# Four-layer transformer trunk: two FFNs and one attention block per layer

A Trainium2 kernel in raw Bass, and a series of changes to it. Each change is traced through the code, then its result is given.

The kernel runs four layers, each an FFN, an attention block (stick-breaking, differential or forgetting, chosen by `KINDS`) and a second FFN, with a norm before each part and at the end. Weights arrive as chunks in a 3-slot `raw` buffer; ACT copies each into a 6-slot `w_hi` ring, DVE writes the remainder to `w_lo`, and PE forms the projections from three products of high and low parts. PE accumulates block outputs in the four banks of `acc` and uses the four banks of `work` for projections, scores and small reductions, which ACT and DVE read out. Each engine follows its own unrolled program, in which ACT, DVE and PE run the middle FFN steps in a `Fori` loop. All order between engines comes from counted semaphores such as `lo_ready`, `qk_ready` and `acc_ready`.

## The inputs

The reference program's inputs, by name, type and shape:

~~~text
x: float32 [1, 256, 1024]
norm_g: float32 [4, 3, 1024]
final_g: float32 [1024]
ffn_w_gate: float32 [4, 2, 1024, 2816]
ffn_w_up: float32 [4, 2, 1024, 2816]
ffn_w_down: float32 [4, 2, 2816, 1024]
w_qkv: float32 [4, 1024, 3072]
w_o: float32 [4, 1024, 1024]
diff_lambda: float32 [1, 4, 128]
diff_subln_g: float32 [1, 256]
fox_w_f: float32 [1, 1024, 8]
fox_b_f: float32 [1, 8]
~~~

## The kernel

This version passes the check below. Parts that the changes do not touch are left out, as marked.

~~~python
import math
from contextlib import ExitStack
import numpy as np
import concourse.bass as bass
from concourse import mybir
F32 = mybir.dt.float32
F32R = mybir.dt.float32r
ALU = mybir.AluOpType
ACT = mybir.ActivationFunctionType
AX_X = mybir.AxisListType.X
P = 128
D, T, FF, DEPTH = 1024, 256, 2816, 4
HD = 128
DT = D // P
TB = T // P
COLS = 256
CHUNK = DT * COLS
UNITS = FF // COLS
PAIRS = D // COLS
FFN_CHUNKS = 3 * UNITS
ATT_CHUNKS = 4 * PAIRS
CHUNKS = DEPTH * (2 * FFN_CHUNKS + ATT_CHUNKS)
FFN_TILES = 2 * UNITS
NORMS = 3 * DEPTH + 1
NORM_AT = 5
RAW = 3
RING = 6
SCALE = HD ** -0.5
EPS = 1e-6
NEG = -1e30
TRI = T + P
ROWS = slice(0, P), slice(P, TRI)
STICK, DIFF, FOX = range(3)
KINDS = [i % 3 for i in range(DEPTH)]
ROT = 32
LAM_INIT = 0.8 - 0.6 * math.exp(-0.3 * KINDS.index(DIFF))
C_ONES, C_IDENT, C_LATER, C_CUM = 0, 128, 256, 384
C_STRICT_T, C_CAUSAL, C_COS, C_SIN, C_ROT = 640, 1024, 1408, 1664, 1920
C_END = 1952
ATT_ORDER = ([("v", j) for j in range(PAIRS)] + [("q", 0), ("k", 0), ("q", 1), ("k", 1)]
             + [x for j in range(2, PAIRS) for x in (("q", j), ("k", j), ("o", j - 2))]
             + [("o", PAIRS - 2), ("o", PAIRS - 1)])
FFN_ORDER = ([("gate", 0), ("up", 0)] + [x for u in range(1, UNITS) for x in (("gate", u), ("up", u), ("down", u - 1))]
             + [("down", UNITS - 1)])
def constants():
    c = np.zeros((P, C_END), np.float32)
    a = np.arange(P)
    c[:, C_ONES:C_ONES + P] = 1.0
    c[:, C_IDENT:C_IDENT + P] = np.eye(P)
    c[:, C_LATER:C_LATER + P] = a[:, None] >= a[None, :]
    c[:, C_CUM:C_CUM + P] = a[:, None] <= a[None, :]
    c[:, C_CUM + P:C_CUM + 2 * P] = 1.0
# ... lines 53 to 67 left out
def phases():
    out, chunk, ffn = [], 0, 0
    for layer in range(DEPTH):
        for part in range(3):
            att = part == 1
            out.append((layer, 3 * layer + part, chunk, att, layer if att else ffn))
            chunk += ATT_CHUNKS if att else FFN_CHUNKS
            ffn += not att
    return out
def trunk(nc, stream, x_in, gains, consts, lam_in, subln_in, wf_in, bf_in, out):
    with ExitStack() as ctx:
        def sb(name, shape, dt=F32):
            return ctx.enter_context(nc.sbuf_tensor(name, shape, dt))
        def sem(name):
            return ctx.enter_context(nc.semaphore(name))
# ... lines 83 to 117 left out
        acc = ctx.enter_context(nc.psum_tensor("acc", [P, 4, 512], F32))
        work = ctx.enter_context(nc.psum_tensor("work", [P, 4, 512], F32))
# ... lines 120 to 176 left out
        def proj(w, c):
            return w[:, c % RING, :].rearrange("p (k n) -> p k n", k=DT)
        def down(w, c):
            return w[:, c % RING, :].rearrange("p (k n) -> p k n", k=2)
        def acc_tile(d):
            return acc[:, d // 2, (d % 2) * T:(d % 2 + 1) * T]
        def ffn_steps(run, c0):
            def first(s):
                return c0 + max(0, 3 * s - 1)
            run(0, first(0), 0)
            run(1, first(1), 0)
            yield (UNITS - 3) // 2, lambda turn: (run(2, first(2), turn), run(3, first(3), turn))
            run(UNITS - 1, first(UNITS - 1), 0)
        def slot_free(eng, c, turn=0):
# ... lines 191 to 195 left out
            if (what, j) in (("down", UNITS - 1), ("o", PAIRS - 1)):
                eng.wait_ge(acc_ready, DT * (n + 1))
            elif what == "gate":
                eng.wait_ge(gate_used, no * UNITS + j + 1 + turn * 2)
            elif what == "up":
                eng.wait_ge(gu_psum, no * FFN_TILES + 2 * j + 2 + turn * 4)
            elif what == "down":
                eng.wait_ge(down_used, no * (UNITS - 1) + j + 1 + turn * 2)
            elif what == "v":
                eng.wait_ge(v_psum, layer * PAIRS + j + 1)
            elif what == "o":
                eng.wait_ge(out_used, layer * (PAIRS - 1) + j + 1)
            else:
                eng.wait_ge(qk_psum, 2 * (layer * PAIRS + j) + (what == "k") + 1)
        block = ctx.enter_context(nc.Block())
        @block.sync
        def _(sp):
            def load(c, chunk):
                sp.dma_start(raw[:, c % RAW, :], stream[chunk]).then_inc(raw_loaded[c % RAW], 16)
# ... lines 215 to 233 left out
        def _(pool):
            nc.gpsimd.memset(half_neg[:], -0.5).then_inc(const_ready, 1)
            pool.wait_ge(const_ready, 1)
            for n in range(NORMS):
                pool.wait_ge(mean_ready, n + 1)
                nc.gpsimd.tensor_tensor(r_col[:], mean[:], half_neg[:], ALU.pow).then_inc(r_col_ready, 1)
        @block.scalar
        def _(act):
            split = [0]
            own = [0]
            def own_step():
                own[0] += 1
                act.wait_ge(act_step, own[0])
            def hi(c, turn=0):
                act.wait_ge(raw_loaded[c % RAW], 16 * (c // RAW + 1) + turn * (16 * RING // RAW))
                slot_free(act, c, turn)
                nc.scalar.activation(w_hi[:, c % RING, :], raw[:, c % RAW, :], ACT.Copy).then_inc(hi_ready, 1)
            def split_to(c):
                while split[0] <= min(c, CHUNKS - 1):
                    hi(split[0])
                    split[0] += 1
            def ffn(layer, n, c0, _, f):
                split_to(c0 + 4)
                def step(s, c, turn):
                    t0 = f * FFN_TILES + 2 * s
                    def split_next(k):
                        if 2 <= s < UNITS - 1:
                            hi(c + 3 + k, turn)
                        else:
                            split_to(c + 3 + k if s else c + 4)
                    for k in range(2):
                        t = t0 + k
                        if k == 0 or s < UNITS - 1:
                            split_next(k)
                        act.wait_ge(gu_scaled, t + 1 + turn * 4)
                        nc.scalar.activation(silu_sb[t % 2], gu_sb[t % 2][:, 0, :], ACT.Silu).then_inc(silu_ready, 1)
                        if k == 1 and s < UNITS - 1:
                            split_next(2)
                        act.wait_ge(h_ready, t + 1 + turn * 4)
                        if k == 0 and s >= 2:
                            act.wait_ge(down_used, f * (UNITS - 1) + s - 1 + turn * 2)
                        nc.scalar.activation(m_hi[:, t % 4, :], h_sb[t % 2], ACT.Copy).then_inc(h_hi_ready, 1)
                for turns, body in ffn_steps(step, c0):
                    with act.Fori(0, turns) as turn:
                        body(turn)
                    split[0] = c0 + 3 * (UNITS - 2) - 1 + RING
                split_to(c0 + FFN_CHUNKS + 2)
            def attention(layer, n, c0, _, kind):
                first = layer * PAIRS
                kind = KINDS[layer]
                for c in range(PAIRS):
                    split_to(c0 + c + 3)
                    act.wait_ge(v_psum, first + c + 1)
                    if c == 0:
                        act.wait_ge(r_col_ready, n + 1)
# ... lines 289 to 302 left out
                def weights(b):
                    if kind == STICK:
                        act.wait_ge(logw_ready, KINDS[:layer].count(STICK) * PAIRS + b - first + 1)
                        nc.scalar.activation(w_t[:], s_b, ACT.Exp).then_inc(w_ready, 1)
                    else:
                        maps = 1 if kind == DIFF else 2
                        act.wait_ge(mixed_psum, b + 1)
                        nc.scalar.activation(w_t[:, 0:maps], attn[:, 0:maps], ACT.Copy).then_inc(w_ready, 1)
                def mix(b):
                    act.wait_ge(pv_psum, b + 1)
                    slot = 2 * (b % 2)
                    if kind != DIFF:
                        nc.scalar.activation(m_hi[:, slot:slot + 2, :], halves(work[:, 0, :]),
                                             ACT.Copy).then_inc(mix_hi_ready, 1)
                        return
                    nc.scalar.activation(head_out, work[:, 0, :], ACT.Copy)
                    nc.scalar.activation(scratch[:, 2, 0:2 * T], work[:, 0, :], ACT.Square).then_inc(osq_ready, 1)
                def sub_norm(b):
                    act.wait_ge(ovar_ready, b - first + 1)
                    nc.scalar.activation(scratch[:, 2, 0:T], scratch[:, 2, 0:T], ACT.Ln).then_inc(act_step, 1)
                    own_step()
                    nc.scalar.activation(scratch[:, 2, 0:T], scratch[:, 2, 0:T], ACT.Exp, scale=-0.5).then_inc(or_ready, 1)
                def sub_norm_split(b):
                    slot = 2 * (b % 2)
                    act.wait_ge(on_ready, b - first + 1)
                    for h in range(2):
                        ins = nc.scalar.activation(m_hi[:, slot + h, :], head_out[:, h * T:(h + 1) * T],
                                                   ACT.Identity, scale=subln_s[:, h:h + 1])
                    ins.then_inc(mix_hi_ready, 1)
# ... lines 332 to 364 left out
            def gains_and_squares(n):
                for d in range(DT):
                    if n:
                        act.wait_ge(x_updated, DT * (n - 1) + d + 1)
                    if n < NORMS - 1:
                        nc.scalar.activation(xg_hi[:, d, :], x[:, d, :], ACT.Identity,
                                             scale=gain[:, n, d:d + 1]).then_inc(xg_hi_ready, 1)
                    if d % 2:
                        nc.scalar.activation(squares[:, d - 1:d + 1, :], x[:, d - 1:d + 1, :],
                                             ACT.Square).then_inc(squares_ready, 1)
            act.wait_ge(gain_loaded, 16)
            act.wait_ge(x_loaded, 16)
# ... lines 377 to 381 left out
        def _(dve):
            split = [0]
            own = [0]
            def done(ins):
                own[0] += 1
                ins.then_inc(dve_step, 1)
                dve.wait_ge(dve_step, own[0])
            def lo(c, turn=0):
                dve.wait_ge(hi_ready, c + 1 + turn * RING)
                nc.vector.tensor_tensor(w_lo[:, c % RING, :], raw[:, c % RAW, :], w_hi[:, c % RING, :].bitcast(F32),
                                        ALU.subtract).then_inc(lo_ready, 1)
            def split_to(c):
                while split[0] <= min(c, CHUNKS - 1):
                    lo(split[0])
                    split[0] += 1
            def norm_mean(n):
                dve.wait_ge(var_ready, n + 1)
                nc.vector.tensor_scalar(mean[:], acc[:, 0, 0:TB], 1.0 / D, EPS, ALU.mult, ALU.add).then_inc(mean_ready, 1)
            def norm_diag(n):
                if n == 0:
                    dve.wait_ge(const_loaded, 16 * 5)
                dve.wait_ge(r_col_ready, n + 1)
                for tb in range(TB):
                    ins = nc.vector.tensor_scalar(r_diag[:, tb * P:(tb + 1) * P], ident, r_col[:, tb:tb + 1], None,
                                                  ALU.mult)
                ins.then_inc(r_diag_ready, 1)
            def norm_row(n):
                dve.wait_ge(r_row_psum, n + 1)
                nc.vector.tensor_copy(r_row[:], acc[:, 1, 0:T]).then_inc(r_row_ready, 1)
            def ffn(layer, n, c0, _, f):
# ... lines 412 to 418 left out
                def step(s, c, turn):
                    t0 = f * FFN_TILES + 2 * s
                    def split_next(k):
                        if 2 <= s < UNITS - 1:
                            lo(c + 3 + k, turn)
                        else:
                            split_to(c + 3 + k if s else c + 4)
                    for k in range(2):
                        t = t0 + k
                        dve.wait_ge(gu_psum, t + 1 + turn * 4)
                        nc.vector.tensor_tensor(gu_sb[t % 2], halves(work[:, t % 4, :]), both(r_row[:]),
                                                ALU.mult).then_inc(gu_scaled, 1)
                        if k == 0 or s < UNITS - 1:
                            split_next(2 * k)
                        dve.wait_ge(silu_ready, t + 1 + turn * 4)
                        nc.vector.tensor_tensor(h_sb[t % 2], silu_sb[t % 2], gu_sb[t % 2][:, 1, :],
                                                ALU.mult).then_inc(h_ready, 1)
                        if k == 0 and s < UNITS - 1:
                            split_next(1)
                        dve.wait_ge(h_hi_ready, t + 1 + turn * 4)
                        nc.vector.tensor_tensor(m_lo[:, t % 4, :], h_sb[t % 2], m_hi[:, t % 4, :].bitcast(F32),
                                                ALU.subtract).then_inc(h_split, 1)
                for turns, body in ffn_steps(step, c0):
                    with dve.Fori(0, turns) as turn:
                        body(turn)
                    split[0] = c0 + 3 * (UNITS - 2) - 1 + RING
                split_to(c0 + FFN_CHUNKS + 1)
            def attention(layer, n, c0, _, kind):
                kind = KINDS[layer]
                first = layer * PAIRS
                split_to(c0 + 2)
                norm_mean(n)
                norm_diag(n)
                split_to(c0 + 3)
                norm_row(n)
                split_to(c0 + 4)
                if kind == DIFF:
                    lp = lam_q[:].rearrange("p (a b) -> p a b", b=2)
                    nc.vector.tensor_tensor(lam_p[:], lp[:, :, 0], lp[:, :, 1], ALU.mult).then_inc(lam_in_ready, 1)
                    nc.vector.tensor_scalar(subln_s[:], subln[:], 1.0 - LAM_INIT, None, ALU.mult)
                    dve.wait_ge(lam_exp, 1)
                    done(nc.vector.tensor_tensor(lam[:, 0:1], lam_e[:, 0:1], lam_e[:, 1:2], ALU.subtract))
                    done(nc.vector.tensor_scalar(lam[:, 1:2], lam[:, 0:1], LAM_INIT, None, ALU.add))
                if kind == FOX:
                    dve.wait_ge(f_psum, 1)
                    for tb in range(TB):
                        ins = nc.vector.scalar_tensor_tensor(
                            out=fg[:, 0, tb, :], in0=work[:, 3, tb * 8:(tb + 1) * 8], scalar=r_col[:, tb:tb + 1],
                            in1=bf[:], op0=ALU.mult, op1=ALU.add)
                    ins.then_inc(f_ready, 1)
                    dve.wait_ge(f_ln, 1)
# ... lines 470 to 472 left out
                dve.wait_ge(r_row_ready, n + 1)
                def forget_cums():
                    dve.wait_ge(cum_psum, 1)
                    nc.vector.tensor_copy(flat(cum_col[:]), work[:, 3, 0:2 * 8])
                    for head in range(2 * PAIRS):
                        for tb in range(TB):
                            ins = nc.vector.tensor_scalar(lf_wide[:, head, tb, :], ones, fg[:, 3, tb, head:head + 1],
                                                          None, ALU.mult)
                    ins.then_inc(lf_wide_ready, 1)
                def forget_bias():
                    for pair in range(PAIRS):
                        dve.wait_ge(bias_psum, pair + 1)
                        for h in range(2):
                            bank = work[:, (2 + pair) % 4, h * T:(h + 1) * T]
                            head = 2 * pair + h
                            nc.vector.tensor_tensor(wide[:, head, 0:P], causal[:, 0:P], bank[:, 0:P], ALU.subtract)
                            ins = nc.vector.tensor_tensor(wide[:, head, P:TRI], causal[:, P:TRI], bank, ALU.subtract)
                        ins.then_inc(bias_ready, 1)
                    dve.wait_ge(bias_ready, PAIRS)
                def scale_qk(dst, bank, count, scale):
                    dve.wait_ge(qk_psum, count)
                    nc.vector.scalar_tensor_tensor(out=dst[:], in0=halves(work[:, bank, :]), scalar=scale,
                                                   in1=both(r_row[:]), op0=ALU.mult,
                                                   op1=ALU.mult).then_inc(rope_in if kind == DIFF else qk_ready, 1)
                def rotate(dst, bank, k):
                    turned = wide[0:ROT, 0:2, 0:T]
                    dve.wait_ge(rope_psum, k)
                    nc.vector.tensor_tensor(dst[0:ROT], dst[0:ROT], both(cos), ALU.mult)
                    done(nc.vector.tensor_tensor(turned, halves(work[0:ROT, bank, :]), both(sin), ALU.mult))
                    nc.vector.tensor_tensor(dst[0:ROT], dst[0:ROT], turned, ALU.add).then_inc(qk_ready, 1)
                def log_weights(b):
                    dve.wait_ge(mixed_psum, b + 1)
                    nc.vector.tensor_tensor(s_b, s_a, attn, ALU.subtract).then_inc(logw_ready, 1)
                def mix(b):
                    slot = 2 * (b % 2)
                    dve.wait_ge(mix_hi_ready, b + 1)
                    nc.vector.tensor_tensor(m_lo[:, slot:slot + 2, :], halves(work[:, 0, :]),
                                            m_hi[:, slot:slot + 2, :].bitcast(F32),
                                            ALU.subtract).then_inc(mix_ready, 1)
                def sub_norm_mean(b):
                    dve.wait_ge(ovar_psum, b - first + 1)
                    nc.vector.tensor_scalar(scratch[:, 2, 0:T], work[:, 1, 0:T], 1.0 / COLS, EPS, ALU.mult,
                                            ALU.add).then_inc(ovar_ready, 1)
                def sub_norm(b):
                    dve.wait_ge(or_ready, b - first + 1)
                    nc.vector.tensor_tensor(halves(head_out), halves(head_out), both(scratch[:, 2, 0:T]),
                                            ALU.mult).then_inc(on_ready, 1)
                def sub_norm_split(b):
                    slot = 2 * (b % 2)
                    dve.wait_ge(mix_hi_ready, b + 1)
                    for h in range(2):
                        ins = nc.vector.scalar_tensor_tensor(
                            out=m_lo[:, slot + h, :], in0=head_out[:, h * T:(h + 1) * T],
                            scalar=subln_s[:, h:h + 1], in1=m_hi[:, slot + h, :].bitcast(F32),
                            op0=ALU.mult, op1=ALU.subtract)
                    ins.then_inc(mix_ready, 1)
                def mask(a):
                    j = a - first
                    dve.wait_ge(scores_psum, a + 1)
                    if kind == STICK:
                        nc.vector.tensor_tensor(s_a, attn, both(strict_t), ALU.add).then_inc(scores_ready, 1)
                        return
                    if kind == DIFF:
                        done(nc.vector.tensor_tensor(s_a, attn, both(causal), ALU.add))
                    else:
                        for h in range(2):
                            for tb, cols in enumerate(ROWS):
                                ins = nc.vector.scalar_tensor_tensor(
                                    out=s_a[:, h, cols], in0=attn[:, h, cols], scalar=cum_col[:, tb, 2 * j + h:2 * j + h + 1],
                                    in1=wide[:, 2 * j + h, cols], op0=ALU.add, op1=ALU.add)
                        done(ins)
                    for tb, cols in enumerate(ROWS):
                        ins = nc.vector.tensor_reduce(row_max[:, :, tb], s_a[:, :, cols], AX_X, ALU.max)
                    done(ins)
                    nc.vector.tensor_scalar(neg_max[:], row_max[:], -1.0, None, ALU.mult).then_inc(scores_ready, 1)
                def normalise(a):
                    dve.wait_ge(exp_ready, a + 1)
                    if kind == STICK:
                        nc.vector.scalar_tensor_tensor(out=s_c, in0=s_a, scalar=0.0, in1=s_c, op0=ALU.max,
                                                       op1=ALU.add).then_inc(mix_in, 1)
                        return
                    done(nc.vector.reciprocal(row_inv[:], row_sum[:]))
                    if kind == FOX:
                        for h in range(2):
                            for tb, cols in enumerate(ROWS):
                                ins = nc.vector.tensor_scalar(s_a[:, h, cols], s_b[:, h, cols],
                                                              row_inv[:, h, tb:tb + 1], None, ALU.mult)
                        ins.then_inc(mix_in, 1)
                        return
                    for tb, cols in enumerate(ROWS):
                        ins = nc.vector.tensor_scalar(s_a[:, 1, cols], s_b[:, 1, cols], row_inv[:, 1, tb:tb + 1],
                                                      lam[:, 1:2], ALU.mult, ALU.mult)
                    done(ins)
                    for tb, cols in enumerate(ROWS):
                        ins = nc.vector.scalar_tensor_tensor(
                            out=s_a[:, 0, cols], in0=s_b[:, 0, cols], scalar=row_inv[:, 0, tb:tb + 1],
                            in1=s_a[:, 1, cols], op0=ALU.mult, op1=ALU.subtract)
                    ins.then_inc(mix_in, 1)
                for j in range(PAIRS + 1):
# ... lines 572 to 583 left out
                    if j < PAIRS:
                        scale_qk(k_t, 1, 2 * a + 2, 1.0)
                        if kind == DIFF:
                            rotate(k_t, 1, 2 * j + 2)
                        if kind == FOX and j == 0:
                            forget_bias()
                    if j and kind != DIFF:
                        mix(b)
                    if j and kind == DIFF:
                        sub_norm_mean(b)
                    if j < PAIRS:
                        mask(a)
                        if kind != DIFF:
                            split_to(q_chunk + 5)
                    if j and kind == DIFF:
                        sub_norm(b)
                    if j < PAIRS:
                        normalise(a)
                    if j and kind == DIFF:
                        sub_norm_split(b)
                    if j < PAIRS:
                        split_to(q_chunk + 5)
                split_to(c0 + ATT_CHUNKS + 1)
            def update(n, scale):
                for d in range(DT + 1):
                    if d < DT and n:
                        if d % 2 == 0:
                            dve.wait_ge(acc_ready, DT * (n - 1) + d + 2)
                        nc.vector.scalar_tensor_tensor(out=x[:, d, :], in0=acc_tile(d), scalar=scale, in1=x[:, d, :],
                                                       op0=ALU.mult, op1=ALU.add).then_inc(x_updated, 1)
                    if d and n < NORMS - 1:
                        dve.wait_ge(xg_hi_ready, DT * n + d)
                        nc.vector.scalar_tensor_tensor(
                            out=xg_lo[:, d - 1, :], in0=x[:, d - 1, :], scalar=gain[:, n, d - 1:d],
                            in1=xg_hi[:, d - 1, :].bitcast(F32), op0=ALU.mult, op1=ALU.subtract).then_inc(xg_ready, 1)
                    if d >= 5 and d % 2 or d == DT:
                        at = d - 3 if d < DT else DT - 2
                        dve.wait_ge(squares_ready, n * DT // 2 + at // 2 + 1)
                        done(nc.vector.tensor_tensor(squares[:, 0:2, :], squares[:, 0:2, :],
                                                     squares[:, at:at + 2, :], ALU.add))
                nc.vector.tensor_tensor(squares[:, 0, :], squares[:, 0, :], squares[:, 1, :],
                                        ALU.add).then_inc(square_sum_ready, 1)
            dve.wait_ge(gain_loaded, 16)
            dve.wait_ge(x_loaded, 16)
            update(0, 1.0)
            for phase in phases():
                (attention if phase[3] else ffn)(*phase)
                update(phase[1] + 1, 1.0 if phase[3] else 0.5)
            n = NORMS - 1
            norm_mean(n)
# ... lines 634 to 636 left out
            for d in range(DT):
                nc.vector.scalar_tensor_tensor(out=x[:, d, :], in0=x[:, d, :], scalar=gain[:, n, d:d + 1],
                                               in1=r_row[:], op0=ALU.mult, op1=ALU.mult).then_inc(y_ready, 1)
        @block.tensor
        def _(pe):
            def product(dst, a_hi, a_lo, b_hi, b_lo, start, stop, skip=False):
                nc.tensor.matmul(dst, a_hi, b_hi, start=start, stop=False, skip_group_check=skip)
                nc.tensor.matmul(dst, a_hi, b_lo, start=False, stop=False, skip_group_check=skip)
                return nc.tensor.matmul(dst, a_lo, b_hi, start=False, stop=stop, skip_group_check=skip)
            def project(dst, c, col):
                for k in range(DT):
                    ins = product(dst, proj(w_hi, c)[:, k, col:col + P], proj(w_lo, c)[:, k, col:col + P],
                                  xg_hi[:, k, :], xg_lo[:, k, :], start=k == 0, stop=k == DT - 1)
                return ins
            def contract_pair(c, slot, first, last):
                for d, t in [(d, t) for bank in range(0, DT, 2) for t in range(2) for d in (bank, bank + 1)]:
                    ins = product(acc_tile(d), down(w_hi, c)[:, t, d * P:(d + 1) * P],
                                  down(w_lo, c)[:, t, d * P:(d + 1) * P], m_hi[:, slot + t, :], m_lo[:, slot + t, :],
                                  start=first and t == 0 and d % 2 == 0, stop=last and t == 1, skip=True)
                    if last and t == 1:
                        ins.then_inc(acc_ready, 1)
                return ins
            def norm_var(n):
                if n == 0:
                    pe.wait_ge(const_loaded, 16 * 5)
                pe.wait_ge(square_sum_ready, n + 1)
                for tb in range(TB):
                    ins = nc.tensor.matmul(acc[:, 0, tb:tb + 1], squares[:, 0, tb * P:(tb + 1) * P], ones[:, 0:1],
                                           start=True, stop=True)
                ins.then_inc(var_ready, 1)
            def norm_row(n):
                pe.wait_ge(r_diag_ready, n + 1)
                nc.tensor.matmul(acc[:, 1, 0:T], ones, r_diag[:], start=True, stop=True).then_inc(r_row_psum, 1)
            def ffn(layer, n, c0, _, f):
                def first_step():
                    for parts in (((0,), (1,)) if n == 0 else ((0, 1),)):
                        pe.wait_ge(lo_ready, c0 + parts[-1] + 1)
                        for k in range(DT):
                            if parts[0] == 0:
                                pe.wait_ge(xg_ready, DT * n + k + 1)
                            for part in parts:
                                for i in range(2):
                                    t = f * FFN_TILES + i
                                    ins = product(work[:, t % 4, part * T:(part + 1) * T],
                                                  proj(w_hi, c0 + part)[:, k, i * P:(i + 1) * P],
                                                  proj(w_lo, c0 + part)[:, k, i * P:(i + 1) * P],
                                                  xg_hi[:, k, :], xg_lo[:, k, :],
                                                  start=k == 0 and part == 0, stop=k == DT - 1, skip=True)
                                    if k == DT - 1 and part:
                                        ins.then_inc(gu_psum, 1)
                                    elif k == DT - 1 and i:
                                        ins.then_inc(gate_used, 1)
                            if k == NORM_AT and parts[-1] == 1:
                                norm_var(n)
                    norm_row(n)
                def step(s, c, turn):
                    if s == 0:
                        first_step()
                        return
                    pe.wait_ge(lo_ready, c + 2 + turn * RING)
                    for k in range(2):
                        t = f * FFN_TILES + 2 * s + k
                        if s >= 2:
                            pe.wait_ge(gu_scaled, t - 3 + turn * 4)
                        ins = project(work[:, t % 4, 0:T], c, k * P)
                        if k == 1:
                            ins.then_inc(gate_used, 1)
                        project(work[:, t % 4, T:2 * T], c + 1, k * P).then_inc(gu_psum, 1)
                    unit_down(s - 1, c + 2, turn).then_inc(down_used, 1)
                def unit_down(u, c, turn, last=False):
                    pe.wait_ge(lo_ready, c + 1 + turn * RING)
                    pe.wait_ge(h_split, f * FFN_TILES + 2 * u + 2 + turn * 4)
                    return contract_pair(c, (f * FFN_TILES + 2 * u) % 4, u == 0, last)
                for turns, body in ffn_steps(step, c0):
                    with pe.Fori(0, turns) as turn:
                        body(turn)
                unit_down(UNITS - 1, c0 + FFN_CHUNKS - 1, 0, True)
            def attention(layer, n, c0, _, kind):
                kind = KINDS[layer]
                first = layer * PAIRS
                for chunks in ((0, 1), (2,), (3,)):
# ... lines 718 to 731 left out
                    if chunks[0] == 0:
                        norm_row(n)
                pe.wait_ge(v_ready, first + PAIRS)
                if kind == DIFF:
                    pe.wait_ge(lam_in_ready, 1)
                    nc.tensor.matmul(work[:, 3, 0:2], ones, lam_p[:], start=True, stop=True).then_inc(lam_psum, 1)
                if kind == FOX:
                    for tb in range(TB):
# ... lines 740 to 744 left out
                    ins.then_inc(f_psum, 1)
                def head_projection(c, bank, h):
                    pe.wait_ge(lo_ready, c + 1)
                    ins = project(work[:, bank, h * T:(h + 1) * T], c, h * P)
                    if h:
                        ins.then_inc(qk_psum, 1)
                def rotate(t, bank, j, k):
                    pe.wait_ge(rope_in, 2 * j + k)
                    nc.tensor.matmul(work[0:ROT, bank, :], rot, flat(t[0:ROT]), start=True,
                                     stop=True).then_inc(rope_psum, 1)
                def forget_cums():
                    pe.wait_ge(logf_ready, 1)
                    nc.tensor.matmul(work[:, 3, 0:8], cum[:, 0:P], fg[:, 3, 0, :], start=True, stop=True)
                    nc.tensor.matmul(work[:, 3, 8:16], ones, fg[:, 3, 0, :], start=True, stop=False)
                    nc.tensor.matmul(work[:, 3, 8:16], cum[:, 0:P], fg[:, 3, 1, :], start=False,
                                     stop=True).then_inc(cum_psum, 1)
                def forget_bias():
                    pe.wait_ge(lf_wide_ready, 1)
                    for pair in range(PAIRS):
                        if pair >= 2:
                            pe.wait_ge(qk_ready, 2 * first + pair - 1)
                        for h in range(2):
                            bank, head = work[:, (2 + pair) % 4, h * T:(h + 1) * T], 2 * pair + h
                            nc.tensor.matmul(bank, lf_wide[:, head, 0, :], cum, start=True, stop=True)
                            ins = nc.tensor.matmul(bank[:, P:T], lf_wide[:, head, 1, :], cum[:, 0:P], start=False,
                                                   stop=True, skip_group_check=True)
                        ins.then_inc(bias_psum, 1)
                    pe.wait_ge(bias_ready, 2)
                def scores(a):
                    pe.wait_ge(qk_ready, 2 * a + 2)
                    for h in range(2):
                        q, k, bank = q_t[:, h, :], k_t[:, h, :], work[:, 2 + h, :]
                        if kind == STICK:
                            nc.tensor.matmul(bank[:, 0:T], k[:, 0:P], q, start=True, stop=True)
                            ins = nc.tensor.matmul(bank[:, T:TRI], k[:, P:T], q[:, P:T], start=True, stop=True)
                        else:
                            nc.tensor.matmul(bank[:, 0:P], q[:, 0:P], k[:, 0:P], start=True, stop=True)
                            ins = nc.tensor.matmul(bank[:, P:TRI], q[:, P:T], k, start=True, stop=True)
                    ins.then_inc(scores_psum, 1)
                def mixed(b):
                    pe.wait_ge(mix_in, b + 1)
                    for h in range(1 if kind == DIFF else 2):
                        bank = work[:, 2 + h, :]
                        if kind == STICK:
                            nc.tensor.matmul(bank[:, 0:TRI], later, s_c[:, h, :], start=True, stop=True)
                            ins = nc.tensor.matmul(bank[:, P:T], ones, s_c[:, h, T:TRI], start=False, stop=True,
                                                   skip_group_check=True)
                        else:
                            for at in range(0, TRI, P):
                                ins = nc.tensor.transpose(bank[:, at:at + P], s_a[:, h, at:at + P], ident)
                    ins.then_inc(mixed_psum, 1)
                def weighted_values(b):
                    pe.wait_ge(w_ready, b + 1)
                    for h in range(2):
                        bank, cols = work[:, 0, h * T:(h + 1) * T], slice((2 * (b - first) + h) * HD, (2 * (b - first) + h + 1) * HD)
                        w = w_t[:, 0 if kind == DIFF else h, :]
                        nc.tensor.matmul(bank, v[:, 0, cols], w[:, 0:T], start=True, stop=True)
                        ins = nc.tensor.matmul(bank[:, P:T], v[:, 1, cols], w[:, T:TRI], start=False, stop=True,
                                               skip_group_check=True)
                    ins.then_inc(pv_psum, 1)
                def output_squares(j):
                    pe.wait_ge(osq_ready, j)
                    nc.tensor.matmul(work[:, 1, 0:T], ones, scratch[:, 2, 0:T], start=True, stop=False)
                    nc.tensor.matmul(work[:, 1, 0:T], ones, scratch[:, 2, T:2 * T], start=False,
                                     stop=True).then_inc(ovar_psum, 1)
                def output(j):
                    c, b = c0 + ATT_ORDER.index(("o", j)), first + j
                    pe.wait_ge(lo_ready, c + 1)
                    pe.wait_ge(mix_ready, b + 1)
                    ins = contract_pair(c, 2 * (b % 2), j == 0, j == PAIRS - 1)
                    if j < PAIRS - 1:
                        ins.then_inc(out_used, 1)
                for j in range(PAIRS):
                    a, b = first + j, first + j - 1
                    c = c0 + ATT_ORDER.index(("q", j))
                    if j >= 2:
                        pe.wait_ge(osq_ready, j - 1) if kind == DIFF else pe.wait_ge(mix_ready, b)
                    if kind == FOX and j == 1:
                        pe.wait_ge(bias_ready, PAIRS)
                    head_projection(c, 0, 0)
                    if kind == FOX and j == 0:
                        forget_cums()
                    head_projection(c, 0, 1)
                    if kind == DIFF and j >= 2:
                        pe.wait_ge(ovar_ready, j - 1)
                    head_projection(c + 1, 1, 0)
                    if kind == DIFF:
                        rotate(q_t, 0, j, 1)
                    if j:
                        mixed(b)
                    head_projection(c + 1, 1, 1)
                    if kind == FOX and j == 0:
                        forget_bias()
                    if j:
                        pe.wait_ge(qk_ready, 2 * a + 1)
                        weighted_values(b)
                    if kind == DIFF:
                        rotate(k_t, 1, j, 2)
                    if j >= 2 and (kind == DIFF or j < PAIRS - 1):
                        output(j - 2)
                    if j and kind == DIFF:
                        pe.wait_ge(qk_ready, 2 * a + 2)
                        output_squares(j)
                    scores(a)
                    if j == PAIRS - 1:
                        output(PAIRS - 2 if kind == DIFF else j - 2)
                if kind != DIFF:
                    mixed(first + PAIRS - 1)
                    output(PAIRS - 2)
                else:
                    mixed(first + PAIRS - 1)
                weighted_values(first + PAIRS - 1)
                if kind == DIFF:
                    output_squares(PAIRS)
                output(PAIRS - 1)
# ... lines 860 to 863 left out
def kernel(x, norm_g, final_g, ffn_w_gate, ffn_w_up, ffn_w_down, w_qkv, w_o,
# ... lines 865 to 898 left out
    args = [nc.dram_tensor(f"{name}_dram", arr.shape, F32, kind="ExternalInput").ap() for name, arr in arrays.items()]
    out = nc.dram_tensor("out_dram", (P, DT, T), F32, kind="ExternalOutput").ap()
# ... lines 901 to 904 left out
~~~

## The check

Each version is built for the chip and then run in the instruction-level simulator with its race detector on. The run must end, and the outputs must be finite and agree with the reference within bounds. A version can fail by a data race (a PSUM bank conflict among them), a semaphore race, a deadlock, NaN or inf, wrong values, a read of memory that it has not written, or a refusal by the build. The simulator fills memory that was never written with NaN and refuses most reads of bytes that still belong to an earlier tile.

## Change 1, to the kernel above

~~~diff
--- before.py
+++ after.py
@@ -843,7 +843,6 @@
                     if j >= 2 and (kind == DIFF or j < PAIRS - 1):
                         output(j - 2)
                     if j and kind == DIFF:
-                        pe.wait_ge(qk_ready, 2 * a + 2)
                         output_squares(j)
                     scores(a)
                     if j == PAIRS - 1:
~~~

The change removes PE's wait on `qk_ready` before `output_squares(j)` in the DIFF layer, leaving the waits inside `output_squares` and `scores`. Two things are to be checked: whether `scores(a)` still starts only after `q_t` and `k_t` are final, and whether DVE's last read of `work` bank 1 in `rotate(k_t, 1, ...)` is ordered before `output_squares` overwrites that bank.

`scores(a)` opens with its own `pe.wait_ge(qk_ready, 2 * a + 2)`. In the DIFF layer the final addition of each DVE `rotate` raises `qk_ready`, once for `q_t` and once for `k_t` per pair. Count `2 * a + 2` therefore covers both tensors, and `scores(a)` keeps its order.

At `j == 1`, PE's `rotate(k_t, 1, j, 2)` waits for `rope_in` at 4, writes `work[0:ROT, 1, :]` and raises `rope_psum`. DVE then multiplies `dst[0:ROT]` by `cos`, reads the bank into `turned`, and adds, raising `qk_ready`. Its next step, `sub_norm_mean(b)`, blocks on `ovar_psum`, so the read is reported by `dve_step` and `qk_ready` alone.

`output(j - 2)` starts at `j == 2`, so PE goes straight to `output_squares(1)`, which awaits `osq_ready` at 1. ACT's `mix(b)` raises that after `pv_psum`, and `weighted_values(b)` was issued before the k rotation. PE then writes `work[:, 1, 0:T]`, partitions 0 to 31 included, with DVE's read unordered. The Trainium skill's PSUM page calls two engines in one bank and quadrant at once a collision.

Verdict: it fails with a data race.

Result: the version failed with a data race.

~~~text
PsumBankConflict: PSUM bank conflict (core 0): PE WRITE(work) and the earlier DVE READ(work) both use PSUM bank 5, partitions 0-31, and nothing orders them: the earlier instruction is DVE instruction #488 and engine PE is only synchronized with DVE instructions through #486. Two engines may not access one 2048-byte PSUM bank within the same 32-partition quadrant at the same time, reads included and whether or not their bytes overlap (here partitions 0-31 on DVE and 0-127 on PE): the bank is one single-ported RAM per partition and the hardware does not arbitrate. On trn2 the NEFF runs to completion and NRT reports TRAINIUM_NC_ERROR_TYPE_PSUM_COLLISION (NRT_EXEC_COMPLETED_WITH_ERR, code 1004), a colliding read can return corrupted data and a colliding Activation or DVE write is mostly dropped; measured for every pairing of a PE write, an Activation read or write and a DVE read or write in one block, clean across quadrants and across banks. Order the two with a semaphore wait, or put them on different banks. (neuron-cc's scheduler fences such pairs, in a pass concourse does not run; Tile serializes the accesses to each PSUM bank.)
[cut]
~~~

## Change 2, to the kernel above

~~~diff
--- before.py
+++ after.py
@@ -22,6 +22,7 @@
 CHUNKS = DEPTH * (2 * FFN_CHUNKS + ATT_CHUNKS)
 FFN_TILES = 2 * UNITS
 NORMS = 3 * DEPTH + 1
+V_BANK = 2, 3, 2, 0
 NORM_AT = 5
 RAW = 3
 RING = 6
@@ -37,7 +38,7 @@
 C_ONES, C_IDENT, C_LATER, C_CUM = 0, 128, 256, 384
 C_STRICT_T, C_CAUSAL, C_COS, C_SIN, C_ROT = 640, 1024, 1408, 1664, 1920
 C_END = 1952
-ATT_ORDER = ([("v", j) for j in range(PAIRS)] + [("q", 0), ("k", 0), ("q", 1), ("k", 1)]
+ATT_ORDER = ([("v", 0), ("v", 1), ("q", 0), ("k", 0), ("v", 2), ("v", 3), ("q", 1), ("k", 1)]
              + [x for j in range(2, PAIRS) for x in (("q", j), ("k", j), ("o", j - 2))]
              + [("o", PAIRS - 2), ("o", PAIRS - 1)])
 FFN_ORDER = ([("gate", 0), ("up", 0)] + [x for u in range(1, UNITS) for x in (("gate", u), ("up", u), ("down", u - 1))]
@@ -259,8 +260,10 @@
                     def split_next(k):
                         if 2 <= s < UNITS - 1:
                             hi(c + 3 + k, turn)
+                        elif s:
+                            split_to(c + 3 + k)
                         else:
-                            split_to(c + 3 + k if s else c + 4)
+                            split_to(c + (6 if k == 3 else 5))
                     for k in range(2):
                         t = t0 + k
                         if k == 0 or s < UNITS - 1:
~~~

The change places the first q and k chunks ahead of the last two v chunks in `ATT_ORDER`, adds `V_BANK`, and lets ACT split one chunk further at FFN step 0. Two things are to be checked: whether every attention projection reads the chunk that `ATT_ORDER` places there, and whether ACT's further `hi` call can get its raw data and ring slot without a circular wait.

After the diff `ATT_ORDER` holds `("q", 0)` at offset 2, `("k", 0)` at 3, `("v", 2)` at 4 and `("v", 3)` at 5. PE finds q and k through the list: `c = c0 + ATT_ORDER.index(("q", j))` gives `c0 + 2` for pair 0, and `c + 1` gives `c0 + 3`. PE's value loop counts chunks by number, `for chunks in ((0, 1), (2,), (3,)):`, and the diff leaves it alone.

Value pairs 2 and 3 are thus projected from `c0 + 2` and `c0 + 3`, the chunks that q and k of pair 0 also use, while their own weights sit at `c0 + 4` and `c0 + 5`. `weighted_values(b)` then mixes those columns of `v` in every layer.

ACT calls `split_next` with 0, 1 and 2, so its new bound at step 0 is `c0 + 5`. After the first phase, that ring slot held `c0 - 1`, released by the previous phase's `acc_ready`. The raw slot held `c0 + 2`, which DVE subtracts before awaiting `silu_ready`. No circle forms; the attention output is simply computed from the wrong weights.

Verdict: it gives wrong values.

Result: the version gave wrong values.

~~~text
output 0 (1, 256, 1024): relative error 1.174e+00 (under 2e-2 is asked for); farthest at (0, 104, 195): -26.355669021606445 for 19.08584213256836
~~~

## Change 3, to the kernel above

~~~diff
--- before.py
+++ after.py
@@ -433,11 +433,13 @@
                         dve.wait_ge(silu_ready, t + 1 + turn * 4)
                         nc.vector.tensor_tensor(h_sb[t % 2], silu_sb[t % 2], gu_sb[t % 2][:, 1, :],
                                                 ALU.mult).then_inc(h_ready, 1)
-                        if k == 0 and s < UNITS - 1:
+                        if k == 0 and 0 < s < UNITS - 1:
                             split_next(1)
                         dve.wait_ge(h_hi_ready, t + 1 + turn * 4)
                         nc.vector.tensor_tensor(m_lo[:, t % 4, :], h_sb[t % 2], m_hi[:, t % 4, :].bitcast(F32),
                                                 ALU.subtract).then_inc(h_split, 1)
+                        if s == 0 and k == 1:
+                            split_next(3)
                 for turns, body in ffn_steps(step, c0):
                     with dve.Fori(0, turns) as turn:
                         body(turn)
@@ -452,9 +454,10 @@
                 split_to(c0 + 3)
                 norm_row(n)
                 split_to(c0 + 4)
-                if kind == DIFF:
+                if layer == 0:
                     lp = lam_q[:].rearrange("p (a b) -> p a b", b=2)
                     nc.vector.tensor_tensor(lam_p[:], lp[:, :, 0], lp[:, :, 1], ALU.mult).then_inc(lam_in_ready, 1)
+                if kind == DIFF:
                     nc.vector.tensor_scalar(subln_s[:], subln[:], 1.0 - LAM_INIT, None, ALU.mult)
                     dve.wait_ge(lam_exp, 1)
                     done(nc.vector.tensor_tensor(lam[:, 0:1], lam_e[:, 0:1], lam_e[:, 1:2], ALU.subtract))
~~~

The change moves one DVE `split_next` call at FFN step 0 to the step's end, and computes `lam_p` in layer 0 instead of the DIFF layer. Two things are to be checked: whether `lam_q` is loaded by then and `lam_p` stays intact until PE's matmul reads it, and whether the chunks step 1 needs still reach `lo_ready` in time.

Layer 0's attention has `n` equal to 1, and `lam_q` is read there after `norm_mean(n)` has waited for `var_ready` at 2. The first of those counts is PE's `norm_var(0)`, which waits for `const_loaded` at `16 * 5`. `trunk` takes five inputs beside `stream`, `x_in` and `gains`: `consts`, `lam_in`, `subln_in`, `wf_in` and `bf_in`. At 80 all five transfers have landed, `lam_q` included. The product is traced once and raises `lam_in_ready` to 1, so PE's wait for 1 in the DIFF layer finds `lam_p` complete from that single write. The matmul into bank 3 still follows `pe.wait_ge(v_ready, first + PAIRS)`.

At FFN step 0, `c` is `c0`, and DVE's `split_next(0)` runs `split_to(c0 + 4)` before it awaits `silu_ready`. That leaves `split[0]` at `c0 + 5`. The dropped `split_next(1)` and the added `split_next(3)` both ask for `c0 + 4` again and emit nothing. Step 1 has `c` equal to `c0 + 2` and needs `lo_ready` at `c0 + 4`, then `c0 + 5` for `unit_down`; with `split[0]` at `c0 + 5` before DVE awaits `silu_ready`, both are supplied.

Verdict: it passes the check.

Result: the version passed the check.
